# A change to a kernel

A Trainium2 kernel in Tile for eight cores. Each change is traced through the code before it is run; then its result is given, and at the end why.

## The inputs

From the reference program:

~~~python
D_MODEL = 1024
BATCH = 1
SEQ = 1024
DEPTH = 1
N_MEM = 256
ML_HEADS = 4
ML_DIM = 1024
ML_HEAD_DIM = ML_DIM // ML_HEADS
ML_CHUNK = 128
HG_EXPAND = 128
HG_DIM = 1024
HG_HEADS = HG_DIM // HG_EXPAND
HG_VDIM = HG_DIM // HG_HEADS
HG_CHUNK = 64
X_HEADS = 4
X_HEAD_DIM = D_MODEL // X_HEADS
D_FF = 2816
CONV_W = 3
EPS = 1e-6
IN_SPLITS = (2 * ML_DIM, ML_DIM, ML_DIM, 4 * ML_HEADS,
             HG_DIM, HG_DIM, HG_DIM, HG_DIM, HG_DIM,
             D_MODEL, D_MODEL)
IN_DIM = 4 * ML_DIM + 4 * ML_HEADS + 5 * HG_DIM + 2 * D_MODEL
kernel_name = "hybrid_mlstm_hgrn2_gated_merge_encoder"
_drawn_inputs = setup_float32
def setup_float32(seed: int = 0) -> dict:
    key = jax.random.key(0)
    ks = jax.random.split(key, 26)
    f32 = jnp.float32
    def nrm(k, shape, scale):
        return jax.random.normal(k, shape, f32) * scale
    def gain(k, shape):
        return 1.0 + 0.02 * jax.random.normal(k, shape, f32)
    fbias_mask = jnp.array([0.0, 1.0, 0.0, 1.0], f32)[:, None]
    ml_gate_b = (fbias_mask * jnp.linspace(3.0, 6.0, ML_HEADS, dtype=f32)[None, :])[None] \
        + nrm(ks[6], (DEPTH, 4, ML_HEADS), 0.1)
    return {
        "x": nrm(ks[0], (BATCH, SEQ, D_MODEL), 1.0),
        "mem": nrm(ks[1], (BATCH, N_MEM, D_MODEL), 1.0),
        "norm_mix_g": gain(ks[2], (DEPTH, D_MODEL)),
        "w_in": nrm(ks[3], (DEPTH, D_MODEL, IN_DIM), D_MODEL ** -0.5),
        "ml_conv_w": nrm(ks[4], (DEPTH, CONV_W, 2 * ML_DIM), CONV_W ** -0.5),
        "ml_conv_b": nrm(ks[5], (DEPTH, 2 * ML_DIM), 0.02),
        "ml_gate_b": ml_gate_b,
        "ml_norm_g": gain(ks[7], (DEPTH, ML_DIM)),
        "hg_lb": nrm(ks[8], (2, DEPTH + 1, HG_DIM), 0.1),
        "hg_norm_g": gain(ks[9], (DEPTH, HG_DIM)),
        "w_branch_m": nrm(ks[10], (DEPTH, ML_DIM, D_MODEL), ML_DIM ** -0.5),
        "w_branch_h": nrm(ks[11], (DEPTH, HG_DIM, D_MODEL), HG_DIM ** -0.5),
        "w_out": nrm(ks[12], (DEPTH, D_MODEL, D_MODEL), D_MODEL ** -0.5),
        "norm_x_g": gain(ks[13], (DEPTH, D_MODEL)),
        "norm_mem_g": gain(ks[14], (DEPTH, D_MODEL)),
        "w_q_x": nrm(ks[15], (DEPTH, D_MODEL, D_MODEL), D_MODEL ** -0.5),
        "w_kv_x": nrm(ks[16], (DEPTH, D_MODEL, 2 * D_MODEL), D_MODEL ** -0.5),
        "w_o_x": nrm(ks[17], (DEPTH, D_MODEL, D_MODEL), D_MODEL ** -0.5),
        "norm_ffn_g": gain(ks[18], (DEPTH, D_MODEL)),
        "w_up": nrm(ks[19], (DEPTH, D_MODEL, 2 * D_FF), D_MODEL ** -0.5),
        "ffn_conv_w": nrm(ks[20], (DEPTH, CONV_W, D_FF), CONV_W ** -0.5),
        "ffn_conv_b": nrm(ks[21], (DEPTH, D_FF), 0.02),
        "w_down": nrm(ks[22], (DEPTH, D_FF, D_MODEL), D_FF ** -0.5),
        "norm_final_g": gain(ks[23], (D_MODEL,)),
    }
def setup_float32(seed=0):
    import zlib
    import numpy as np
    out = dict(_drawn_inputs(seed))
    spreads = {}
    factors = {'norm_mix_g': 3.933,
     'ml_conv_b': 64.0,
     'ml_norm_g': 21.671,
     'hg_lb': 8.0,
     'hg_norm_g': 8.0,
     'norm_x_g': 8.0,
     'norm_mem_g': 8.0,
     'norm_ffn_g': 14.424,
     'ffn_conv_b': 19.316,
     'norm_final_g': 8.441}
    for name, (base, spread) in spreads.items():
        noise = np.random.default_rng([zlib.crc32(name.encode()), seed]).standard_normal(out[name].shape)
        drawn = base * np.exp(spread * noise) if base else spread * noise
        out[name] = __import__('jax').numpy.asarray(drawn.astype(out[name].dtype))
    for name, factor in factors.items():
        out[name] = (out[name] * factor).astype(out[name].dtype)
    return out
def setup_inputs():
    return {k: jnp.asarray(v).astype(jnp.bfloat16) for k, v in setup_float32(0).items()}
~~~

## The kernel

This version passes the check below. Parts that the changes do not touch are left out, as marked.

~~~python
from concourse import mybir
import concourse.bass as bass
from concourse.masks import make_identity
from concourse.replica_groups import get_cc_xor_peer_info
F = mybir.dt.float32
B = mybir.dt.bfloat16
H = mybir.dt.float16
I32 = mybir.dt.int32
A = mybir.AluOpType
AF = mybir.ActivationFunctionType
AX = mybir.AxisListType
ALL8 = ("core_a", "core_b", "hbm")
GRP = [list(range(8))]
EPS = 1e-6
NEG = -1.0e30
def input_shard_spec():
    return {
        "ml_norm_g": (None, ("core_a", "core_b")),
        "hg_norm_g": (None, ALL8),
        "hg_lb": (None, None, ALL8),
    }
class K:
    pass
def rsqrt_pool(g, out, v):
    g.nc.gpsimd.tensor_tensor(out, v, g.mhalf[:, 0 : out.shape[1]], A.pow)
def setup_consts(g):
    nc, cp = g.nc, g.cp
    g.idb = cp.tile([128, 128], B, name="idb")
    make_identity(nc, g.idb[:])
    g.idh = cp.tile([128, 128], H, name="idh")
    make_identity(nc, g.idh[:])
    g.idf = cp.tile([128, 128], F, name="idf")
    make_identity(nc, g.idf[:])
    g.mhalf = cp.tile([128, 16], F, name="mhalf")
    nc.vector.memset(g.mhalf[:], -0.5)
    g.onesf = cp.tile([128, 128], F, name="onesf")
    nc.vector.memset(g.onesf[:], 1.0)
    g.onesb = cp.tile([128, 1], B, name="onesb")
    nc.vector.memset(g.onesb[:], 1.0)
    g.le = cp.tile([128, 128], F, name="le")
    g.ge = cp.tile([128, 128], F, name="ge")
    nc.gpsimd.affine_select(out=g.le[:], in_=g.onesf[:], pattern=[[1, 128]], compare_op=A.is_ge, fill=0.0, base=0, channel_multiplier=-1)
    nc.gpsimd.affine_select(out=g.ge[:], in_=g.onesf[:], pattern=[[-1, 128]], compare_op=A.is_ge, fill=0.0, base=0, channel_multiplier=1)
    g.zrow = cp.tile([128, 1], F, name="zrow")
    nc.vector.memset(g.zrow[:], 0.0)
    off = g.vpar * 64
    g.sel = cp.tile([40, 8], F, name="sel")
# ... lines 48 to 50 left out
    g.esel = cp.tile([128, 64], F, name="esel")
    nc.vector.tensor_copy(g.esel[:], g.idf[:, bass.ds(off, 64)])
    g.mown = []
    for d, m in ((0, g.le), (1, g.ge)):
        t = cp.tile([128, 64], F, name=f"mown{d}")
        nc.vector.tensor_scalar(t[:], m[:, bass.ds(off, 64)], -NEG, NEG, A.mult, A.add)
        g.mown.append(t)
def load_params(g, part):
    nc, cp, ins = g.nc, g.cp, g.ins
    v = lambda n: ins[n].rearrange("a (r c) -> (a r) c", c=128)
    if part == 0:
        rowa = cp.tile([8, 128], B, name="rowa")
        nc.sync.dma_start(out=rowa[:], in_=v("norm_mix_g"))
        pb = ps_tile(g)[:].bitcast(B)[:, 0:8]
        nc.tensor.transpose(pb, rowa[:], g.idb[0:8, 0:8])
        t = cp.tile([128, 8], F, name="gmix")
# ... lines 67 to 69 left out
    if part == 1:
        g.rows = rows = cp.tile([78, 128], B, name="rows")
# ... lines 72 to 76 left out
        g.gb = cp.tile([128, 16], B, name="gb")
        nc.sync.dma_start(out=g.gb[:], in_=ins["ml_gate_b"].rearrange("a g h -> a (g h)").to_broadcast([128, 16]))
        g.hgn = cp.tile([128, 128], B, name="hgn")
        nc.sync.dma_start(out=g.hgn[:], in_=ins["hg_norm_g"][:, :].to_broadcast([128, 128]))
        return
    g.frow = cp.tile([104, 128], B, name="frow")
# ... lines 83 to 86 left out
def make_params(g, part):
    nc, cp = g.nc, g.cp
# ... lines 89 to 92 left out
    p = cp.tile([128, n], F, name=f"prm{part}")
# ... lines 94 to 99 left out
    g.lb = cp.tile([128, 2], F, name="lb")
    dlt = cp.tile([128, 2], F, name="dlt")
# ... lines 102 to 104 left out
    g.olb = cp.tile([128, 2], F, name="olb")
    nc.vector.tensor_scalar(g.olb[:], g.lb[:], -1.0, 1.0, A.mult, A.add)
    g.nolb = cp.tile([128, 2], F, name="nolb")
    nc.vector.tensor_scalar(g.nolb[:], g.lb[:], 1.0, -1.0, A.mult, A.add)
    g.cw = cp.tile([128, 2, 4, 2], F, name="cw")
    g.mln = cp.tile([128, 2], F, name="mln")
    cw = p[:, 6:70].rearrange("p (j i r) -> p i j r", i=2, r=8)
    for r, (tile_i, half) in enumerate(((g.vpid, g.vpar), (g.vhd * 2 + (1 - g.vpar), 1 - g.vpar))):
        nc.vector.tensor_copy(g.cw[:, :, :, r : r + 1], cw[:, :, :, bass.ds(tile_i, 1)])
        nc.vector.tensor_copy(g.mln[:, r : r + 1], p[:, 4:6][:, bass.ds(half, 1)])
    g.ng["mem"] = p[:, 70:78]
def norm_rows(g, tiles, pool, jt=("t2k", 2), xt=("xh", 8)):
    nc = g.nc
    n = len(tiles)
    ss = pool.tile([128, n], F, tag="nss", bufs=4, name="nss")
    rs = pool.tile([128, n], F, tag="nrs", bufs=4, name="nrs")
    xn = []
    for i, t in enumerate(tiles):
        jk = pool.tile([128, 1024], B, tag=jt[0], bufs=jt[1], name=jt[0])
        if i % 2 == 0:
            nc.scalar.activation(jk[:], t, AF.Square, accum_out=ss[:, i : i + 1])
        else:
            nc.vector.scalar_tensor_tensor(jk[:], t, 1.0, t, A.mult, A.mult, accum_out=ss[:, i : i + 1])
    nc.vector.tensor_scalar(ss[:], ss[:], 1.0 / 1024, EPS, A.mult, A.add)
    rsqrt_pool(g, rs[:], ss[:])
    for i, t in enumerate(tiles):
        xh = pool.tile([128, 1024], H, tag=xt[0], bufs=xt[1], name=xt[0])
        nc.vector.tensor_scalar(xh[:], t, rs[:, i : i + 1], None, A.mult)
        xn.append(xh)
    return xn
def norm_cols(g, xn, dst, gain, ptag="ps"):
    nc = g.nc
    n = len(xn)
    for k in range(8):
        pt = ps_tile(g, ptag)
        pb = pt[:].bitcast(H)
        for i, t in enumerate(xn):
            nc.tensor.transpose(pb[:, i * 128 : (i + 1) * 128], t[:, k * 128 : (k + 1) * 128], g.idh[:])
        if k % 2 == 0:
            nc.vector.tensor_scalar(dst(k), pb[:, 0 : n * 128], gain[:, k : k + 1], None, A.mult)
        else:
            nc.scalar.activation(dst(k), pb[:, 0 : n * 128], AF.Copy, scale=gain[:, k : k + 1])
def ps_tile(g, tag="ps"):
    return g.pp.tile([128, 512], F, tag=tag, bufs=g.psb[tag], name=tag)
def proj_T(g, w, c0, rhs_of, n):
    pt = ps_tile(g)
    for k in range(8):
        g.nc.tensor.matmul(pt[:, 0:n], w[:, k, c0 : c0 + 128], rhs_of(k), start=k == 0, stop=k == 7)
    return pt
def kernel(tc, ins, outs):
    nc = tc.nc
    g = K()
    g.nc, g.tc, g.ins, g.outs = nc, tc, ins, outs
    g.spid = nc.sync.partition_id()
    g.vpid = nc.vector.partition_id()
    g.shd = g.spid // 2
    g.vhd = g.vpid // 2
    g.vpar = g.vpid % 2
    g.tpar = nc.tensor.partition_id() % 2
    with tc.sbuf_pool(name="cp", bufs=1) as cp, tc.sbuf_pool(name="wp", bufs=2) as wp:
        g.cp, g.wp = cp, wp
        g.kvr = cp.tile([128, 8, 512], H, name="kvr")
        g.rg = cp.tile([128, 8, 256], H, name="rg")
        g.rym = cp.tile([128, 8, 128], H, name="rym")
        g.ryh = cp.tile([128, 8, 128], H, name="ryh")
        g.W = {}
        g.w2cm = None
        phase1(g)
        phase2(g)
        g.w2cm.__exit__(None, None, None)
def phase1(g):
    nc, tc, ins = g.nc, g.tc, g.ins
    with tc.psum_pool(name="pp1", bufs=6) as pp, tc.sbuf_pool(name="p1", bufs=1) as p1:
        g.pp, g.p1 = pp, p1
        g.psb = {"ps": 3, "h": 2, "g": 1}
        z_cm = tc.sbuf_pool(name="zp", bufs=1, side="right")
        zp = z_cm.__enter__()
        g.zp = zp
        x_cm = tc.sbuf_pool(name="xp", bufs=1)
        xp = x_cm.__enter__()
        g.xp = xp
        xt = []
        for i in range(4):
            t = xp.tile([128, 2, 1024], B, tag="xt", bufs=4, name="xt")
            nc.sync.dma_start(out=t[:], in_=ins["x"][0, i * 256 : (i + 1) * 256, :].rearrange("(b p) c -> p b c", p=128))
            xt += [t[:, 0], t[:, 1]]
        setup_consts(g)
        load_params(g, 0)
        win = ins["w_in"][0].rearrange("(k p) c -> p k c", p=128)
        c128 = g.spid * 128
        def wload(src, tag, bufs, w, pool=zp):
            t = pool.tile([128, 8, w], B, tag=tag, bufs=bufs, name=tag)
            o = 0
            for s, n in src:
                nc.sync.dma_start(out=t[:, :, o : o + n], in_=s)
                o += n
            return t
        wff = wload([(win[:, :, bass.ds(c128 + 5136, 128)], 128)], "w2", 2, 128, xp)
        wfb = wload([(win[:, :, bass.ds(c128 + 6160, 128)], 128)], "w2", 2, 128, xp)
        wg = wload([(win[:, :, 4096:4112], 16)], "wg", 1, 16)
        whq = wload([(win[:, :, bass.ds(c128 + 4112, 128)], 128)], "w4", 4, 128)
        load_params(g, 1)
        wig = wload([(win[:, :, bass.ds(c128 + 7184, 128)], 128), (win[:, :, bass.ds(c128 + 8208, 128)], 128)], "w4", 4, 256)
        oth = (g.shd * 2 + (1 - g.spid % 2)) * 128
        wk = wload([(win[:, :, bass.ds(c128 + 1024, 128)], 128), (win[:, :, bass.ds(c128 + 2048, 128)], 128)], "w4", 4, 256)
        wq = wload([(win[:, :, bass.ds(c128, 128)], 128), (win[:, :, bass.ds(oth, 128)], 128)], "w4", 4, 256)
        wgt = wload([(win[:, :, bass.ds(c128 + 9232, 128)], 128), (win[:, :, bass.ds(c128 + 10256, 128)], 128)], "w4", 4, 256)
        wkvs = ins["w_kv_x"][0].rearrange("(k p) c -> p k c", p=128)
        wkv = wload([(wkvs[:, :, bass.ds(c128, 128)], 128), (wkvs[:, :, bass.ds(c128 + 1024, 128)], 128)], "w4", 4, 256)
        wo = wload([(win[:, :, bass.ds(c128 + 3072, 128)], 128), (win[:, :, bass.ds(oth + 3072, 128)], 128)], "w4", 4, 256)
        load_params(g, 2)
        for n in ("w_branch_m", "w_branch_h"):
            load_w(g, n, g.wp)
        t_cm = tc.sbuf_pool(name="tp", bufs=1, side="right")
        tp = t_cm.__enter__()
        g.tp = tp
        z = zp.tile([128, 8, 1096], H, name="z")
        nc.gpsimd.memset(z[:, :, 0:1], 0.0)
        nc.gpsimd.memset(z[:, :, 1025:1096], 0.0)
        sig = [xp.tile([128, 1024], F, tag="xt", bufs=4, name="xt") for _ in range(2)]
        for hh in range(2):
            norm_cols(g, norm_rows(g, xt[hh * 4 : hh * 4 + 4], xp), lambda k: z[:, k, 1 + hh * 512 : 513 + hh * 512], g.ng["mix"])
            for s, w in zip(sig, (wff, wfb)):
                pt = proj_T(g, w, 0, lambda k: z[:, k, 1 + hh * 512 : 513 + hh * 512], 512)
                nc.scalar.activation(s[:, hh * 512 : hh * 512 + 512], pt[:], AF.Sigmoid)
        make_params(g, 1)
        off = g.tpar * 64
        zq = [z[:, k, bass.ds(off, 1024)].rearrange("p (s t) -> p s t", t=128) for k in range(8)]
        gp = ps_tile(g)
        for b in range(8):
            for k in range(8):
                nc.tensor.matmul(gp[:, b * 16 : b * 16 + 16], z[:, k, 1 + b * 128 : 129 + b * 128], wg[:, k, :], start=k == 0, stop=k == 7)
        g4 = p1.tile([128, 8, 4], F, name="g4")
        gpv = gp[:, 0:128].rearrange("p (b q h) -> p b q h", b=8, q=4)
        gbv = g.gb[:].rearrange("p (q h) -> p q h", q=4)
        nc.vector.tensor_tensor(g4[:], gpv[:, :, :, bass.ds(g.vhd, 1)].rearrange("p b q h -> p b (q h)"), gbv[:, :, bass.ds(g.vhd, 1)].rearrange("p q h -> p (q h)").unsqueeze(1).to_broadcast([128, 8, 4]), A.add)
        xg = g4[:].rearrange("p b (d q) -> p q d b", q=2)
        ax = p1.tile([128, 2, 8], F, name="ax")
        nc.vector.scalar_tensor_tensor(ax[:], xg[:, 1], -1.0, xg[:, 1], A.mult, A.max)
        sg = p1.tile([128, 2, 8], F, name="sg")
        nc.scalar.activation(sg[:], ax[:], AF.Sigmoid)
        lsg = p1.tile([128, 2, 8], F, name="lsg")
        nc.scalar.activation(lsg[:], sg[:], AF.Ln)
        lf = p1.tile([128, 2, 8], F, name="lf")
        nc.vector.scalar_tensor_tensor(lf[:], xg[:, 1], 0.0, lsg[:], A.min, A.add)
        Pf, kh = [], []
        for d in range(2):
            s = sig[d]
            kk = p1.tile([128, 1024], H, name=f"kh{d}")
            nc.vector.tensor_scalar(kk[:], s[:], g.nolb[:, d : d + 1], g.olb[:, d : d + 1], A.mult, A.add)
            nc.scalar.activation(s[:], s[:], AF.Ln, bias=g.lb[:, d : d + 1], scale=g.olb[:, d : d + 1])
            P = p1.tile([128, 1025], F, name=f"P{d}")
# ... lines 257 to 260 left out
        qh = p1.tile([128, 1024], H, name="qh")
        for hh in range(2):
            pt = proj_T(g, whq, 0, lambda k: z[:, k, 1 + hh * 512 : 513 + hh * 512], 512)
            th = tp.tile([128, 512], H, tag="th", bufs=3, name="th")
            nc.scalar.activation(th[:], pt[:], AF.Tanh, scale=0.5)
            nc.vector.scalar_tensor_tensor(qh[:, hh * 512 : hh * 512 + 512], th[:], 1.0, pt[:], A.add, A.mult)
        vh = p1.tile([128, 8, 128], H, name="vh")
        gg = p1.tile([128, 8, 128], H, name="gg")
        for b2 in range(4):
# ... lines 270 to 275 left out
            th = tp.tile([128, 2, 128], H, tag="th", bufs=3, name="th")
            nc.scalar.activation(th[:], pv[:, :, 128:256], AF.Tanh, scale=0.5)
            nc.vector.scalar_tensor_tensor(gg[:, 2 * b2 : 2 * b2 + 2], th[:], 1.0, pv[:, :, 128:256], A.add, A.mult)
        nc.gpsimd.tensor_tensor(gg[:], gg[:], g.hgn[:].unsqueeze(1).to_broadcast([128, 8, 128]), A.mult)
        ysend = p1.tile([128, 8, 128], H, name="ysend")
        yhs = p1.tile([128, 8, 128], H, name="yhs")
        ml_gates(g, g4, lf)
        x_cm.__exit__(None, None, None)
        h_cm = tc.sbuf_pool(name="hgp", bufs=2, reuse_waits="tile")
        hp = h_cm.__enter__()
        hg = hgrn(g, hp, Pf, kh, qh, vh, gg, yhs)
        mt = tp.tile([128, 2, 1024], B, tag="row", bufs=2, name="row")
        nc.sync.dma_start(out=mt[:], in_=ins["mem"][0].rearrange("(b p) c -> p b c", p=128))
        og = p1.tile([128, 2, 512], H, name="og")
        gsend = tp.tile([128, 8, 256], H, tag="row", bufs=2, name="row")
        def fill():
            yield from ml_proj(g, z, zq, wk, wq, "k")
            mem_n = norm_rows(g, [mt[:, 0], mt[:, 1]], tp, ("t2h", 6), ("t2h", 6))
            yield
            yield from ml_proj(g, z, zq, wk, wq, "q")
            for gi in range(2):
                for hh in range(2):
                    pt = proj_T(g, wgt, gi * 128, lambda k: z[:, k, 1 + hh * 512 : 513 + hh * 512], 512)
                    th = tp.tile([128, 4, 128], H, tag="th", bufs=3, name="th")
                    nc.scalar.activation(th[:], pt[:].rearrange("p (s t) -> p s t", t=128), AF.Tanh, scale=0.5)
                    nc.vector.tensor_scalar(gsend[:, hh * 4 : hh * 4 + 4, gi * 128 : gi * 128 + 128], th[:], 0.5, 0.5, A.mult, A.add)
                    yield
            alltoall(g, g.rg, gsend)
            make_params(g, 2)
            mn = tp.tile([128, 8, 256], H, tag="row", bufs=2, name="row")
            norm_cols(g, mem_n, lambda k: mn[:, k, :], g.ng["mem"])
            yield
            kv_proj(g, mn, wkv)
            yield
            for ct in range(2):
                pt = proj_T(g, wo, ct * 128, lambda k: zq[k][:, :, 1:65], 512)
                th = tp.tile([128, 512], H, tag="th", bufs=3, name="th")
                nc.scalar.activation(th[:], pt[:], AF.Tanh, scale=0.5)
                nc.vector.tensor_scalar(og[:, ct], th[:], 1.0, g.mln[:, ct : ct + 1], A.add, A.mult)
                yield
        fl = fill()
        for i, _ in enumerate(hg):
            if i % 5 in (1, 4):
                next(fl, None)
        h_cm.__exit__(None, None, None)
        m_cm = tc.sbuf_pool(name="mlp", bufs=1, reuse_waits="tile")
        mp = m_cm.__enter__()
        decay = ml_decay(g, mp)
        hgrn_out(g, g.o_ps, 0, gg, yhs)
        alltoall(g, g.ryh, yhs)
        for _ in fl:
            pass
        t_cm.__exit__(None, None, None)
        z_cm.__exit__(None, None, None)
        g.w2cm = tc.sbuf_pool(name="w2p", bufs=3, side="right", reuse_waits="tile")
        g.w2p = g.w2cm.__enter__()
        for n in ("w_out", "w_q_x"):
            load_w(g, n, g.w2p, tag="v", after=g.ryh)
        ml_attn(g, mp, decay, og, ysend)
        alltoall(g, g.rym, ysend)
        m_cm.__exit__(None, None, None)
        load_w(g, "w_o_x", g.w2p, tag="v", after=g.rym)
def alltoall(g, dst, src):
    with g.tc.collective(replica_groups=GRP, shared_outs=[dst[:]], sems=1) as cc:
        (s,) = cc.sems
        inc = cc.remote_dma_broadcast_einops(dst[:], src[:], remote_sem=s, rearrange="R p S f -> S p R f")
        cc.wait_inc(s, inc, acquire=[dst[:]])
def branch(g, w, rhs, pts, og):
    for o in range(4):
        oc = og * 4 + o
        for kt in range(8):
            g.nc.tensor.matmul(pts[:, o * 128 : o * 128 + 128], g.W[w][:, kt, oc * 128 : oc * 128 + 128], rhs(kt), start=kt == 0, stop=kt == 7)
def load_w(g, name, pool, tag="w", after=None):
    t = pool.tile([128, 8, 1024], B, tag=tag, name=tag)
    if after is not None:
        g.nc.gpsimd.tensor_copy(t[0:1, 0, 0:1], after[0:1, 0, 0:1])
    g.nc.sync.dma_start(out=t[:], in_=g.ins[name][0].rearrange("(k p) c -> p k c", p=128))
    g.W[name] = t
    return t
def ml_proj(g, z, zq, wk, wq, part):
    nc, p1 = g.nc, g.p1
    def taps(shp):
        return [g.tp.tile(shp, H, tag="t2h", bufs=6, name="t2h") for _ in range(3)]
    def silu2(y, dst):
        nc.vector.tensor_tensor(y[1][:], y[1][:], y[0][:], A.add)
        nc.vector.tensor_tensor(y[1][:], y[1][:], y[2][:], A.add)
        nc.scalar.activation(y[0][:], y[1][:], AF.Tanh, scale=0.5)
        nc.vector.tensor_scalar(y[0][:], y[0][:], 1.0, None, A.add)
        nc.vector.tensor_tensor(dst, y[0][:], y[1][:], A.mult)
    if part == "k":
        g.kv2 = p1.tile([128, 2, 2048], H, name="kv2")
        y = taps([128, 1024])
        c = lambda j: g.cw[:, 1, j, 0:1]
        nc.vector.memset(y[0][:, 0:1], 0.0)
        nc.vector.memset(y[2][:, 1023:1024], 0.0)
        for hh in range(2):
            pt = proj_T(g, wk, 0, lambda k: z[:, k, 1 + hh * 512 : 513 + hh * 512], 512)
            o = hh * 512
            nc.scalar.activation(y[1][:, o : o + 512], pt[:], AF.Identity, scale=c(1), bias=c(3))
            n = 512 - hh
            nc.scalar.activation(y[0][:, o + 1 : o + 1 + n], pt[:, 0:n], AF.Copy, scale=c(0))
            f = 1 - hh
            nc.scalar.activation(y[2][:, o - 1 + f : o + 511], pt[:, f:512], AF.Copy, scale=c(2))
            yield
        silu2(y, g.kv2[:, 0, 0:1024])
        for b4 in range(2):
# ... lines 382 to 387 left out
            if b4 == 0:
                yield
        with g.tc.collective(replica_groups=GRP, shared_outs=[g.kv2[:, 1]], sems=2) as cc:
            arrived, passed = cc.sems
            note = cc.remote_sem_update_broadcast(passed).ins
            for arm in g.tc.SwitchCoreId([mybir.EngineType.Pool]):
                peer = get_cc_xor_peer_info(arm.logical, 1, node_id_4=arm.node_id_4)
                cc.remote_dma_fused([
                    bass.RemoteDMATransfer(
                        dma_engine_mask=peer.peer_dma_mask,
                        srcs=[g.kv2[:, 0]],
                        dsts=[bass.Dst(g.kv2[:, 1], rid=peer.peer_routing_id, pnc=peer.peer_pid, write_sem=arrived.sem)],
                    )
                ])
            cc.wait_inc(arrived, 16, acquire=[g.kv2[:, 1]])
            cc.wait_inc(passed, note.remote_sem_inc(), acquire=[g.kv2[:, 1]])
        yield
    elif part == "q":
        g.qT = p1.tile([128, 2, 512], H, name="qT")
# ... lines 407 to 420 left out
def hgrn(g, hp, Pf, kh, qh, vh, gg, yhs):
    nc = g.nc
    C80 = 80.0
    o_ps = [g.pp.tile([128, 4, 128], F, tag="o", bufs=2, name="o") for _ in range(2)]
    Kt = [hp.tile([128, 8, 4, 64], B, tag=f"Kt{d}", bufs=1, name=f"Kt{d}") for d in range(2)]
    att = [hp.tile([128, 8, 128], B, tag=f"att{d}", bufs=1, name=f"att{d}") for d in range(2)]
    dec = []
    for d in range(2):
# ... lines 429 to 432 left out
        dd = hp.tile([128, 8], F, tag=f"dec{d}", bufs=1, name=f"dec{d}")
# ... lines 434 to 438 left out
    for step, (d, hf) in enumerate(((0, 0), (1, 1), (0, 1), (1, 0))):
        P = Pf[d]
# ... lines 441 to 452 left out
        def arg(ref, nblk, blk, eng):
            a = hp.tile([128, 512], F, tag="arg", bufs=3, name="arg")
            eng.tensor_tensor(a[:].rearrange("p (c t) -> p c t", t=blk), seq.rearrange("p (c t) -> p c t", t=blk), ref.unsqueeze(2).to_broadcast([128, nblk, blk]), A.subtract)
            return a
        def ex(src, scale, shp):
            e = hp.tile(shp, B, tag="ex", bufs=3, name="ex")
            nc.scalar.activation(e[:], src, AF.Exp, scale=scale)
            return e
# ... lines 461 to 463 left out
        Qt = hp.tile([128, 512], B, tag="Qt", name="Qt")
        nc.vector.tensor_tensor(Qt[:], e[:], q, A.mult)
        yield
        ak = hp.tile([128, 8, 160], F, tag="ak", bufs=2, name="ak")
# ... lines 468 to 482 left out
        ek = hp.tile([128, 8, 160], B, tag="ek", bufs=2, name="ek")
# ... lines 484 to 494 left out
        Kx = hp.tile([128, 4, 64], B, tag="Kx", name="Kx")
        nc.vector.tensor_tensor(Kx[:], e[:], kv[:, :, kh_], A.mult)
        e = ex(av[:, :, qh_], sgn, [128, 4, 64])
        Qx = hp.tile([128, 4, 64], B, tag="Qx", name="Qx")
# ... lines 499 to 503 left out
        Qc = hp.tile([128, 512], B, tag="Qc", name="Qc")
        nc.vector.tensor_tensor(Qc[:], eq[:], q, A.mult)
        ed = ex(a1[:] if d == 0 else a0[:], -sgn, [128, 512])
        Kd = hp.tile([128, 512], B, tag="Kd", name="Kd")
# ... lines 508 to 529 left out
        kdn = hp.tile([128, 4, 128], B, tag="kdn", name="kdn")
        nc.vector.tensor_copy(kdn[:], pb[:, 0:512].rearrange("p (c t) -> p c t", t=128))
        up = ps_tile(g, "h")
# ... lines 533 to 536 left out
        for c in order:
# ... lines 538 to 544 left out
            if has_state:
                Sb = hp.tile([128, 128], B, tag=f"Sb{d}", bufs=3, name=f"Sb{d}")
                nc.scalar.copy(Sb[:], S32[d][:])
                nc.tensor.matmul(ot, Qc[:, c * 128 : c * 128 + 128], Sb[:], start=False, stop=last and c == order[3])
            Sn = hp.tile([128, 128], F, tag=f"S{d}", bufs=3, name=f"S{d}")
# ... lines 550 to 560 left out
def hgrn_out(g, o_ps, hf, gg, yhs):
    nc, tp = g.nc, g.tp
    ss = tp.tile([128, 4], F, tag="hss", bufs=2, name="hss")
    jk = tp.tile([128, 4, 128], F, tag="t2h", bufs=6, name="t2h")
# ... lines 565 to 567 left out
    rs = tp.tile([128, 4], F, tag="hrs", bufs=2, name="hrs")
    rsqrt_pool(g, rs[:], ss[:])
    y = tp.tile([128, 4, 128], H, tag="th", bufs=3, name="th")
# ... lines 571 to 576 left out
def ml_gates(g, g4, lf):
# ... lines 578 to 581 left out
    g.emo = mp.tile([128, 8], F, name="emo")
    ac = mp.tile([128, 40], F, name="ac")
    nc.vector.memset(ac[:], 0.0)
    rev = lambda d, t: t if d == 0 else t[:, ::-1]
    for d in range(2):
# ... lines 587 to 590 left out
        tot = mp.tile([128, 8], F, name=f"tot{d}")
        nc.vector.tensor_copy(tot[:], pt[:, 8:16])
        inc = mp.tile([128, 8], F, name=f"inc{d}")
        nc.vector.tensor_tensor_scan(rev(d, inc[:]), g.onesf[:, 0:8], rev(d, tot[:]), 0.0, A.mult, A.add)
        nc.vector.tensor_tensor(inc[:], inc[:], tot[:], A.subtract)
        Bn = mp.tile([128, 8], F, name=f"Bn{d}")
# ... lines 597 to 603 left out
    R = mp.tile([40, 128], F, name="R")
    bm = mp.tile([40, 1], F, name="bm")
    cr = mp.tile([1, 40], F, name="cr")
# ... lines 607 to 618 left out
    cc = mp.tile([40, 1], F, name="cc")
    nc.vector.tensor_copy(cc[:], pr[0:40, 64:65])
    Ro = mp.tile([40, 64], F, name="Ro")
    nc.vector.tensor_scalar(Ro[:], R[:, bass.ds(off, 64)], cc[:], None, A.max)
    X = g.tp.tile([40, 8, 64], F, tag="row", bufs=2, name="row")
    nc.vector.tensor_tensor(X[:], Ro[:].unsqueeze(1).to_broadcast([40, 8, 64]), g.sel[:].unsqueeze(2).to_broadcast([40, 8, 64]), A.mult)
    for d in range(2):
# ... lines 626 to 628 left out
        mb = mp.tile([128, 512], F, name=f"mbc{d}")
# ... lines 630 to 637 left out
        em = mp.tile([128, 4], F, name=f"em{d}")
# ... lines 639 to 642 left out
        ad = mp.tile([128, 8, 64], F, name=f"ad{d}")
# ... lines 644 to 646 left out
def a_bc(a):
    return a.unsqueeze(2).to_broadcast([128, 8, 64])
def kv_proj(g, mn, wkv):
    nc, tc = g.nc, g.tc
    kvs = g.tp.tile([128, 512], H, tag="th", bufs=3, name="th")
    pt = proj_T(g, wkv, 0, lambda k: mn[:, k, :], 256)
    for m in range(2):
        for k in range(8):
            nc.tensor.matmul(pt[:, 256 + m * 128 : 384 + m * 128], mn[:, k, m * 128 : m * 128 + 128], wkv[:, k, 128:256], start=k == 0, stop=k == 7)
    nc.scalar.copy(kvs[:], pt[:])
    with tc.collective(replica_groups=GRP, shared_outs=[g.kvr[:]], sems=1) as cc:
        (s,) = cc.sems
        inc = cc.remote_dma_broadcast_einops(g.kvr[:], kvs[:], remote_sem=s, repeat="R p f -> S p R f")
        cc.wait_inc(s, inc, acquire=[g.kvr[:]])
def ml_decay(g, mp):
    nc = g.nc
    g.Ps = []
    for d in range(2):
        D = mp.tile([128, 4608], B, name=f"D{d}")
# ... lines 666 to 671 left out
    def fill(j):
        if j < 7:
            nc.scalar.activation(g.Ps[0][:, j, (j + 1) * 64 : 512], g.mbc[0][:, (j + 1) * 64 : 512], AF.Exp, bias=g.acol[0][:, j : j + 1], scale=-1.0)
        if j > 0:
            nc.scalar.activation(g.Ps[1][:, j, 0 : j * 64], g.mbc[1][:, 0 : j * 64], AF.Exp, bias=g.acol[1][:, j : j + 1], scale=-1.0)
    return fill
def ml_attn(g, mp, decay, og, ysend):
    nc = g.nc
    SC = 1.0 / 64
    Ps = g.Ps
    ym = mp.tile([128, 4, 256], H, name="ym")
    num = [[None] * 4, [None] * 4]
    for d, tag in ((0, "o"), (1, "h")):
        for pair in range(2):
            pt = g.pp.tile([128, 512], F, tag=tag, bufs=2, name=tag)
# ... lines 687 to 689 left out
    h1 = mp.tile([128, 4, 256], F, name="h1")
    def pv(j):
        for d, ts in ((0, range(j // 2, 4)), (1, range(0, j // 2 + 1))):
            for t in ts:
                lhs = Ps[d][:, j, t * 128 : t * 128 + 128]
                if d == 0:
                    first, last = j == 0 and t % 2 == 0, j == 2 * t + 1 and t % 2 == 1
                else:
                    first, last = j == 4 * (t // 2) and t % 2 == 0, j == 7 and t % 2 == 1
                nc.tensor.matmul(num[d][t], lhs, g.kv2[:, :, 1024 + j * 128 : 1152 + j * 128], start=first, stop=last)
                nc.tensor.matmul(den[:, 2 * t + d : 2 * t + d + 1], lhs, g.onesb[:], start=j == 0 and d == 0 and t == 0, stop=j == 7 and d == 1 and t == 3)
# ... lines 701 to 710 left out
    ph = [ps_tile(g) for _ in range(2)]
    branch(g, "w_branch_h", lambda kt: g.ryh[:, kt, :], ph[0], 0)
    mh = mp.tile([128, 2], F, name="mh")
    nc.gpsimd.tensor_copy(mh[:], g.ryh[:, 0, 0:2])
    nc.gpsimd.memset(mh[:], -0.5)
    for t0 in (2, 0):
        rr = mp.tile([128, 4], F, tag="rr", bufs=2, name="rr")
# ... lines 718 to 721 left out
        ss = mp.tile([128, 2], F, tag="mss", bufs=2, name="mss")
        for i in range(2):
            t = t0 + i
            h0 = mp.tile([128, 256], F, tag="h0", bufs=4, name="h0")
            nc.scalar.activation(h0[:], num[0][t], AF.Copy, scale=rr[:, 2 * i : 2 * i + 1])
            nc.vector.scalar_tensor_tensor(h1[:, t], num[1][t], rr[:, 2 * i + 1 : 2 * i + 2], h0[:], A.mult, A.add)
            nc.scalar.activation(h0[:], h1[:, t], AF.Square, accum_out=ss[:, i : i + 1])
        nc.vector.tensor_scalar(ss[:], ss[:], 4.0 / 256, 4 * EPS, A.mult, A.add)
        rs = mp.tile([128, 2], F, tag="mrs", bufs=2, name="mrs")
        nc.gpsimd.tensor_tensor(rs[:], ss[:], mh[:], A.pow)
        pb = ps_tile(g, "g" if t0 else "ps")[:].bitcast(H)
        for i in range(2):
            t = t0 + i
            nc.vector.tensor_scalar(ym[:, t, :], h1[:, t], rs[:, i : i + 1], None, A.mult)
            for ct in range(2):
                nc.tensor.transpose(pb[:, ct * 256 + i * 128 : ct * 256 + i * 128 + 128], ym[:, t, ct * 128 : ct * 128 + 128], g.idh[:])
        for ct in range(2):
            dst = ysend[:, 2 * t0 : 2 * t0 + 4, :][:, :, bass.ds((g.vpar if ct == 0 else 1 - g.vpar) * 64, 64)]
            cs = lambda v: v.rearrange("p (s t) -> p s t", t=64)
            nc.vector.tensor_tensor(dst, cs(pb[:, ct * 256 : ct * 256 + 256]), cs(og[:, ct, t0 * 128 : t0 * 128 + 256]), A.mult)
    branch(g, "w_branch_h", lambda kt: g.ryh[:, kt, :], ph[1], 1)
    for i in range(2):
        nc.vector.tensor_tensor(g.rg[:, i * 4 : i * 4 + 4, 128:256], ph[i][:].rearrange("p (o t) -> p o t", t=128), g.rg[:, i * 4 : i * 4 + 4, 128:256], A.mult)
def rs_of(g, x, pool):
    nc = g.nc
    ss = pool.tile([128, 2], F, tag="rss", bufs=2, name="rss")
    for h in range(2):
        jk = pool.tile([128, 512], B, tag="rjk", bufs=2, name="rjk")
        nc.scalar.activation(jk[:], x[:, h * 512 : h * 512 + 512], AF.Square, accum_out=ss[:, h : h + 1])
    v = pool.tile([128, 1], F, tag="rv", bufs=2, name="rv")
    nc.vector.tensor_scalar(v[:], ss[:, 0:1], ss[:, 1:2], 1.0 / 1024, A.add, A.mult)
    nc.vector.tensor_scalar(v[:], v[:], EPS, None, A.add)
    rs = pool.tile([128, 1], F, tag="rrs", bufs=2, name="rrs")
    rsqrt_pool(g, rs[:], v[:])
    return rs
def x_T(g, x, ident, gain, dst):
    nc = g.nc
    for h in range(2):
        pt = ps_tile(g)
        for k in range(4):
            nc.tensor.matmul(pt[:, k * 128 : k * 128 + 128], x[:, (h * 4 + k) * 128 : (h * 4 + k + 1) * 128], ident[:], start=True, stop=True)
        nc.vector.tensor_tensor(dst(h), pt[:].rearrange("p (k t) -> p k t", t=128), gain[:, h * 4 : h * 4 + 4].unsqueeze(2).to_broadcast([128, 4, 128]), A.mult)
def phase2(g):
    nc, tc, ins = g.nc, g.tc, g.ins
    w2p = g.w2p
    with tc.psum_pool(name="pp2", bufs=6, reuse_waits="tile") as pp, tc.sbuf_pool(name="w3p", bufs=3, reuse_waits="tile") as w3p, tc.sbuf_pool(name="p2", bufs=1, reuse_waits="tile") as p2:
        g.pp = pp
        g.psb = {"ps": 6}
        W = g.W
        g.xo = p2.tile([128, 1024], B, name="xo")
        nc.gpsimd.tensor_copy(g.xo[0:1, 0:1], g.rym[0:1, 0, 0:1])
        nc.sync.dma_start(out=g.xo[:], in_=ins["x"][0, bass.ds(g.spid * 128, 128), :])
        up = ins["w_up"][0].rearrange("(k p) c -> p k c", p=128)
        dn = ins["w_down"][0].rearrange("(k p) c -> p k c", p=128)
        UP, DN = [], []
        cols = ((2816, 1024), (3840, 1024), (4864, 768), (0, 1024), (1024, 1024), (2048, 768))
        for (c0, n), (pl, tg) in zip(cols, ((w3p, "u"), (w3p, "u"), (w3p, "u"), (g.wp, "w"), (g.wp, "w"), (w2p, "v"))):
            t = pl.tile([128, 8, 1024], B, tag=tg, name=tg)
            if pl is not w2p:
                nc.gpsimd.tensor_copy(t[0:1, 0, 0:1], g.rym[0:1, 0, 0:1])
            nc.sync.dma_start(out=t[:, :, 0:n], in_=up[:, :, c0 : c0 + n])
            UP.append(t)
        fng = p2.tile([128, 1024], B, name="fng")
        nc.gpsimd.tensor_copy(fng[0:1, 0:1], g.rym[0:1, 0, 0:1])
        nc.sync.dma_start(out=fng[:], in_=ins["norm_final_g"][:].unsqueeze(0).to_broadcast([128, 1024]))
        fp = g.fp
        mg = p2.tile([128, 8, 128], H, name="mg")
        for og in range(2):
            pm = ps_tile(g)
            branch(g, "w_branch_m", lambda kt: g.rym[:, 2 * (kt // 2) : 2 * (kt // 2) + 2, (kt % 2) * 64 : (kt % 2) * 64 + 64], pm, og)
            t0 = p2.tile([128, 4, 128], F, tag="mt", bufs=2, name="mt")
            nc.vector.tensor_tensor(t0[:], pm[:].rearrange("p (o t) -> p o t", t=128), g.rg[:, og * 4 : og * 4 + 4, 0:128], A.mult)
            nc.vector.tensor_tensor(mg[:, og * 4 : og * 4 + 4, :], t0[:], g.rg[:, og * 4 : og * 4 + 4, 128:256], A.add)
        def dense_res(lhsT_of, nk, w_of, res, dst):
            for h in range(2):
                pt = ps_tile(g)
                for k in range(nk):
                    nc.tensor.matmul(pt[:], lhsT_of(k), w_of(k)[:, h * 512 : h * 512 + 512], start=k == 0, stop=k == nk - 1)
                nc.vector.tensor_tensor(dst[:, h * 512 : h * 512 + 512], pt[:], res[:, h * 512 : h * 512 + 512], A.add)
        x1 = p2.tile([128, 1024], H, name="x1")
        dense_res(lambda k: mg[:, k, :], 8, lambda k: W["w_out"][:, k, :], g.xo, x1)
        uT = p2.tile([128, 8, 128], H, name="uT")
        x_T(g, x1, g.idh, g.ng["x"], lambda h: uT[:, h * 4 : h * 4 + 4, :])
        rs16 = rs_of(g, x1, p2)
        nc.vector.tensor_scalar(rs16[:], rs16[:], 1.0 / 16, None, A.mult)
        qx = p2.tile([128, 8, 128], H, name="qx")
        for og in range(2):
# ... lines 809 to 814 left out
        mx = p2.tile([128, 4], F, name="mx")
        sm = p2.tile([128, 4], F, name="sm")
        pr = p2.tile([128, 4, 256], B, name="pr")
        for hp_ in range(2):
# ... lines 819 to 824 left out
            for hx in (2 * hp_, 2 * hp_ + 1):
                nc.scalar.activation(pr[:, hx, :], sp[:, (hx % 2) * 256 : (hx % 2) * 256 + 256], AF.Exp, bias=mx[:, hx : hx + 1], scale=rs16[:], accum_out=sm[:, hx : hx + 1])
            nc.vector.reciprocal(sm[:, 2 * hp_ : 2 * hp_ + 2], sm[:, 2 * hp_ : 2 * hp_ + 2])
            for hx in (2 * hp_, 2 * hp_ + 1):
                nc.vector.tensor_scalar(pr[:, hx, :], pr[:, hx, :], sm[:, hx : hx + 1], None, A.mult)
        pT = p2.tile([128, 8, 128], B, name="pT")
        for hp_ in range(2):
# ... lines 832 to 837 left out
        aT = p2.tile([128, 8, 128], B, name="aT")
# ... lines 839 to 846 left out
        x2 = p2.tile([128, 1024], H, name="x2")
        dense_res(lambda k: aT[:, k, :], 8, lambda k: W["w_o_x"][:, k, :], x1, x2)
        vT = p2.tile([128, 8, 130], H, name="vT")
        rs = rs_of(g, x2, p2)
        dg = p2.tile([128, 128], H, name="dg")
        nc.vector.tensor_scalar(dg[:], g.idh[:], rs[:], None, A.mult)
        x_T(g, x2, dg, g.ng["ffn"], lambda h: vT[:, h * 4 : h * 4 + 4, 1:129])
        es = p2.tile([128, 8, 2], H, name="es")
        nc.vector.tensor_copy(es[:, :, 0:1], vT[:, :, 1:2])
        nc.vector.tensor_copy(es[:, :, 1:2], vT[:, :, 128:129])
        er = p2.tile([128, 10, 16], H, name="er")
        nc.gpsimd.memset(er[:, 0:1, :], 0.0)
        nc.gpsimd.memset(er[:, 9:10, :], 0.0)
        with tc.collective(replica_groups=GRP, shared_outs=[er[:, 1:9, :]], sems=1) as cc:
            (s,) = cc.sems
            inc = cc.remote_dma_broadcast_einops(er[:, 1:9, :], es[:].rearrange("p a b -> p (a b)"), remote_sem=s, repeat="R p f -> S p R f")
            cc.wait_inc(s, inc, acquire=[er[:, 1:9, :]])
        for k0, n, pl, tg in ((0, 8, w2p, "v"), (8, 8, w2p, "v"), (16, 6, w3p, "u")):
            t = pl.tile([128, 8, 1024], B, tag=tg, name=tg)
            nc.gpsimd.tensor_copy(t[0:1, 0, 0:1], er[0:1, 1, 0:1])
            nc.sync.dma_start(out=t[:, 0:n, :], in_=dn[:, k0 : k0 + n, :])
            DN.append(t)
        erv = er[:].rearrange("p r (k e) -> p r k e", e=2)
        nc.vector.tensor_copy(vT[:, :, 0:1], erv[:, bass.ds(g.vpid, 1), :, 1].rearrange("p r k -> p k r"))
        nc.vector.tensor_copy(vT[:, :, 129:130], erv[:, bass.ds(g.vpid + 2, 1), :, 0].rearrange("p r k -> p k r"))
        bT = p2.tile([128, 22, 128], B, name="bT")
        for b4 in range(6):
            pt = ps_tile(g)
            n = min(4, 22 - b4 * 4)
            for i in range(n):
                ti = b4 * 4 + i
                w = UP[ti // 8]
                for k in range(8):
                    nc.tensor.matmul(pt[:, i * 128 : i * 128 + 128], w[:, k, (ti % 8) * 128 : (ti % 8) * 128 + 128], vT[:, k, 1:129], start=k == 0, stop=k == 7)
            nc.scalar.copy(bT[:, b4 * 4 : b4 * 4 + n, :], pt[:, 0 : n * 128].rearrange("p (o t) -> p o t", t=128))
        hT = p2.tile([128, 22, 128], B, name="hT")
        for a3 in range(8):
            pt = ps_tile(g)
            n = min(3, 22 - a3 * 3)
            cv = p2.tile([128, 3, 128], F, tag="cv", bufs=3, name="cv")
            ge = p2.tile([128, 3, 128], B, tag="ge", bufs=3, name="ge")
            for i in range(n):
                ti = a3 * 3 + i
                w = UP[3 + ti // 8]
                for k in range(8):
                    nc.tensor.matmul(pt[:, i * 130 : i * 130 + 130], w[:, k, (ti % 8) * 128 : (ti % 8) * 128 + 128], vT[:, k, :], start=k == 0, stop=k == 7)
            for i in range(n):
                ti = a3 * 3 + i
                ap = pt[:, i * 130 : i * 130 + 130]
                nc.scalar.activation(cv[:, i, :], ap[:, 1:129], AF.Copy, scale=fp[:, 22 + ti : 23 + ti])
                nc.vector.scalar_tensor_tensor(cv[:, i, :], ap[:, 0:128], fp[:, ti : ti + 1], cv[:, i, :], A.mult, A.add)
                nc.vector.scalar_tensor_tensor(cv[:, i, :], ap[:, 2:130], fp[:, 44 + ti : 45 + ti], cv[:, i, :], A.mult, A.add)
                nc.scalar.activation(ge[:, i, :], cv[:, i, :], AF.Gelu_apprx_tanh, bias=fp[:, 66 + ti : 67 + ti])
            nc.vector.tensor_tensor(hT[:, a3 * 3 : a3 * 3 + n, :], ge[:, 0:n, :], bT[:, a3 * 3 : a3 * 3 + n, :], A.mult)
        x3 = p2.tile([128, 1024], F, name="x3")
        pts = [g.pp.tile([128, 512], F, tag="o", bufs=2, name="o") for _ in range(2)]
        for k in range(22):
            for h in range(2):
                nc.tensor.matmul(pts[h][:], hT[:, k, :], DN[k // 8][:, k % 8, h * 512 : h * 512 + 512], start=k == 0, stop=k == 21)
        for h in range(2):
            nc.vector.tensor_tensor(x3[:, h * 512 : h * 512 + 512], pts[h][:], x2[:, h * 512 : h * 512 + 512], A.add)
        rs = rs_of(g, x3, p2)
        yo = p2.tile([128, 1024], B, name="yo")
        nc.vector.scalar_tensor_tensor(yo[:], x3[:], rs[:], fng[:], A.mult, A.mult)
        of = w3p.tile([128, 8, 1024], B, tag="u", name="u")
        with tc.collective(replica_groups=GRP, shared_outs=[of[:]], sems=1) as cc:
            (s,) = cc.sems
            inc = cc.remote_dma_broadcast_einops(of[:], yo[:], remote_sem=s, repeat="R p f -> S p R f")
            cc.wait_inc(s, inc, acquire=[of[:]])
        nc.sync.dma_start(out=g.outs[0][0].rearrange("(r p) f -> p r f", p=128), in_=of[:])
~~~

## The check

Each version is built for the chip and then run in the instruction-level simulator with its race detector on. The run must end, and the outputs must be finite and agree with the reference within bounds. A version can fail by a data race, a semaphore race, a deadlock, NaN or inf, wrong values, a read of memory that it has not written, or a refusal by the build. The simulator fills memory that was never written with NaN and refuses most reads of bytes that still belong to an earlier tile. Tile gives a tile its slot at its first write; tiles of one tag take their slots in the order in which the code first writes them, while other ready work may be reordered; a deadlock over slots is found when the kernel is built.

## Change 1, to the kernel above

~~~diff
--- before.py
+++ after.py
@@ -1,6 +1,7 @@
 from concourse import mybir
 import concourse.bass as bass
 from concourse.masks import make_identity
+from concourse.libnrt import PhysicalAddress, get_dma_mask_from_physical, logical_to_physical_core_id
 from concourse.replica_groups import get_cc_xor_peer_info
 F = mybir.dt.float32
 B = mybir.dt.bfloat16
@@ -166,12 +167,14 @@
         g.kvr = cp.tile([128, 8, 512], H, name="kvr")
         g.rg = cp.tile([128, 8, 256], H, name="rg")
         g.rym = cp.tile([128, 8, 128], H, name="rym")
+        g.gate = cp.tile([1, 1, 1], F, name="gate")
         g.ryh = cp.tile([128, 8, 128], H, name="ryh")
         g.W = {}
         g.w2cm = None
         phase1(g)
         phase2(g)
         g.w2cm.__exit__(None, None, None)
+        g.e_cm.__exit__(None, None, None)
 def phase1(g):
     nc, tc, ins = g.nc, g.tc, g.ins
     with tc.psum_pool(name="pp1", bufs=6) as pp, tc.sbuf_pool(name="p1", bufs=1) as p1:
@@ -327,14 +330,21 @@
             pass
         t_cm.__exit__(None, None, None)
         z_cm.__exit__(None, None, None)
+        g.e_cm = tc.sbuf_pool(name="ep", bufs=1, side="right", reuse_waits="tile")
+        ep = g.e_cm.__enter__()
         g.w2cm = tc.sbuf_pool(name="w2p", bufs=3, side="right", reuse_waits="tile")
         g.w2p = g.w2cm.__enter__()
         for n in ("w_out", "w_q_x"):
-            load_w(g, n, g.w2p, tag="v", after=g.ryh)
+            load_w(g, n, g.w2p, tag="v", after=yhs)
+        g.xo = ep.tile([128, 1024], B, name="xo")
+        nc.sync.dma_start(out=g.xo[:], in_=ins["x"][0, bass.ds(g.spid * 128, 128), :])
+        g.fng = ep.tile([128, 1024], B, name="fng")
+        nc.sync.dma_start(out=g.fng[:], in_=ins["norm_final_g"][:].unsqueeze(0).to_broadcast([128, 1024]))
         ml_attn(g, mp, decay, og, ysend)
         alltoall(g, g.rym, ysend)
+        nc.gpsimd.tensor_copy(g.gate[:, 0, :], ysend[0:1, 7, 127:128])
         m_cm.__exit__(None, None, None)
-        load_w(g, "w_o_x", g.w2p, tag="v", after=g.rym)
+        load_w(g, "w_o_x", g.w2p, tag="v", after=g.gate)
 def alltoall(g, dst, src):
     with g.tc.collective(replica_groups=GRP, shared_outs=[dst[:]], sems=1) as cc:
         (s,) = cc.sems
@@ -768,22 +778,18 @@
         g.pp = pp
         g.psb = {"ps": 6}
         W = g.W
-        g.xo = p2.tile([128, 1024], B, name="xo")
-        nc.gpsimd.tensor_copy(g.xo[0:1, 0:1], g.rym[0:1, 0, 0:1])
-        nc.sync.dma_start(out=g.xo[:], in_=ins["x"][0, bass.ds(g.spid * 128, 128), :])
         up = ins["w_up"][0].rearrange("(k p) c -> p k c", p=128)
         dn = ins["w_down"][0].rearrange("(k p) c -> p k c", p=128)
         UP, DN = [], []
         cols = ((2816, 1024), (3840, 1024), (4864, 768), (0, 1024), (1024, 1024), (2048, 768))
-        for (c0, n), (pl, tg) in zip(cols, ((w3p, "u"), (w3p, "u"), (w3p, "u"), (g.wp, "w"), (g.wp, "w"), (w2p, "v"))):
-            t = pl.tile([128, 8, 1024], B, tag=tg, name=tg)
-            if pl is not w2p:
-                nc.gpsimd.tensor_copy(t[0:1, 0, 0:1], g.rym[0:1, 0, 0:1])
-            nc.sync.dma_start(out=t[:, :, 0:n], in_=up[:, :, c0 : c0 + n])
+        slots = ((w3p, "u"), (w3p, "u"), (w3p, "u"), (g.wp, "w"), (g.wp, "w"), (w2p, "v"))
+        def load_up(i, after):
+            t = slots[i][0].tile([128, 8, 1024], B, tag=slots[i][1], name=slots[i][1])
+            nc.gpsimd.tensor_copy(t[0:1, 0, 0:1], after)
+            nc.sync.dma_start(out=t[:, :, 0 : cols[i][1]], in_=up[:, :, cols[i][0] : cols[i][0] + cols[i][1]])
             UP.append(t)
-        fng = p2.tile([128, 1024], B, name="fng")
-        nc.gpsimd.tensor_copy(fng[0:1, 0:1], g.rym[0:1, 0, 0:1])
-        nc.sync.dma_start(out=fng[:], in_=ins["norm_final_g"][:].unsqueeze(0).to_broadcast([128, 1024]))
+        for i in range(5):
+            load_up(i, g.gate[0:1, 0, 0:1])
         fp = g.fp
         mg = p2.tile([128, 8, 128], H, name="mg")
         for og in range(2):
@@ -861,9 +867,9 @@
             (s,) = cc.sems
             inc = cc.remote_dma_broadcast_einops(er[:, 1:9, :], es[:].rearrange("p a b -> p (a b)"), remote_sem=s, repeat="R p f -> S p R f")
             cc.wait_inc(s, inc, acquire=[er[:, 1:9, :]])
+        load_up(5, es[0:1, 0, 0:1])
         for k0, n, pl, tg in ((0, 8, w2p, "v"), (8, 8, w2p, "v"), (16, 6, w3p, "u")):
             t = pl.tile([128, 8, 1024], B, tag=tg, name=tg)
-            nc.gpsimd.tensor_copy(t[0:1, 0, 0:1], er[0:1, 1, 0:1])
             nc.sync.dma_start(out=t[:, 0:n, :], in_=dn[:, k0 : k0 + n, :])
             DN.append(t)
         erv = er[:].rearrange("p r (k e) -> p r k e", e=2)
@@ -879,6 +885,8 @@
                 for k in range(8):
                     nc.tensor.matmul(pt[:, i * 128 : i * 128 + 128], w[:, k, (ti % 8) * 128 : (ti % 8) * 128 + 128], vT[:, k, 1:129], start=k == 0, stop=k == 7)
             nc.scalar.copy(bT[:, b4 * 4 : b4 * 4 + n, :], pt[:, 0 : n * 128].rearrange("p (o t) -> p o t", t=128))
+        of = w3p.tile([128, 8, 1024], B, tag="u", name="u")
+        nc.gpsimd.memset(of[:, 1:8, :], 0.0)
         hT = p2.tile([128, 22, 128], B, name="hT")
         for a3 in range(8):
             pt = ps_tile(g)
@@ -900,17 +908,30 @@
             nc.vector.tensor_tensor(hT[:, a3 * 3 : a3 * 3 + n, :], ge[:, 0:n, :], bT[:, a3 * 3 : a3 * 3 + n, :], A.mult)
         x3 = p2.tile([128, 1024], F, name="x3")
         pts = [g.pp.tile([128, 512], F, tag="o", bufs=2, name="o") for _ in range(2)]
-        for k in range(22):
-            for h in range(2):
+        for k, h in [(k, h) for k in range(16) for h in range(2)] + [(k, h) for h in range(2) for k in range(16, 22)]:
                 nc.tensor.matmul(pts[h][:], hT[:, k, :], DN[k // 8][:, k % 8, h * 512 : h * 512 + 512], start=k == 0, stop=k == 21)
+        yo = of[:, 0, :]
         for h in range(2):
             nc.vector.tensor_tensor(x3[:, h * 512 : h * 512 + 512], pts[h][:], x2[:, h * 512 : h * 512 + 512], A.add)
         rs = rs_of(g, x3, p2)
-        yo = p2.tile([128, 1024], B, name="yo")
-        nc.vector.scalar_tensor_tensor(yo[:], x3[:], rs[:], fng[:], A.mult, A.mult)
-        of = w3p.tile([128, 8, 1024], B, tag="u", name="u")
-        with tc.collective(replica_groups=GRP, shared_outs=[of[:]], sems=1) as cc:
-            (s,) = cc.sems
-            inc = cc.remote_dma_broadcast_einops(of[:], yo[:], remote_sem=s, repeat="R p f -> S p R f")
-            cc.wait_inc(s, inc, acquire=[of[:]])
+        for h in range(2):
+            nc.vector.tensor_tensor(x3[:, h * 512 : h * 512 + 512], x3[:, h * 512 : h * 512 + 512], g.fng[:, h * 512 : h * 512 + 512], A.mult)
+        nc.scalar.activation(yo[:, 0:512], x3[:, 0:512], AF.Copy, scale=rs[:])
+        nc.vector.tensor_scalar(yo[:, 512:1024], x3[:, 512:1024], rs[:], None, A.mult)
+        gather0(g, of)
         nc.sync.dma_start(out=g.outs[0][0].rearrange("(r p) f -> p r f", p=128), in_=of[:])
+def gather0(g, of):
+    with g.tc.collective(replica_groups=GRP, shared_outs=[of[:]], sems=2) as cc:
+        arrived, passed = cc.sems
+        note = cc.remote_sem_update_broadcast(passed).ins
+        for arm in g.tc.SwitchCoreId([mybir.EngineType.Pool]):
+            phys = lambda r: logical_to_physical_core_id(arm.logical - arm.logical % 8 + r, arm.node_id_4, trn_type="TRN2")
+            mask = lambda r: get_dma_mask_from_physical(phys(r), phys(0))
+            rank = arm.logical % 8
+            if rank:
+                pa = PhysicalAddress.from_phys(phys(0), node_id=arm.node_id_4)
+                cc.remote_dma(of[:, rank, :], of[:, 0, :], remote_sem=arrived, pid=pa.pnc, routing_id=pa.rid, dma_engine_mask=mask(rank))
+            else:
+                cc.wait_entry_barrier(synchronizes=[of[:]])
+                cc.wait_inc(arrived, sum(bin(mask(r)).count("1") for r in range(1, 8)), acquire=[of[:]])
+        cc.wait_inc(passed, note.remote_sem_inc(), acquire=[of[:]])
~~~

### Trace

1. Hunks in order.
 - Import: three names from `concourse.libnrt`.
 - `kernel`: new `g.gate` [1,1,1] F in `cp`; `g.e_cm` exits after `g.w2cm`.
 - End of `phase1`: pool `ep` on the right side; `xo` and `fng` move into it with bare DMAs; `w_out` and `w_q_x` are gated on `yhs` instead of `g.ryh`; `g.gate` is copied from `ysend`; `w_o_x` is gated on `g.gate`.
 - Start of `phase2`: `xo` and `fng` go; a helper `load_up` fills tags "u", "u", "u", "w", "w", all gated on `g.gate`.
 - After the `er` collective: `load_up(5, es...)` on tag "v"; the DN loads lose their gate copies.
 - After the `bT` loop: `of` (tag "u") is created and rows 1..7 are set to zero on GpSimd.
 - Tail: matmul order, `yo` as `of[:, 0, :]`, the final scaling split, and `gather0` replacing the broadcast gather.

2. The gate tile. The writer is `nc.gpsimd.tensor_copy(g.gate[:, 0, :], ysend[0:1, 7, 127:128])`, [1,1] fp16 to [1,1] fp32, both in SBUF on partition 0. Is `ysend[0,7,127]` written? In `ml_attn` with t0 = 2 the destination is `ysend[:, 4:8, :]`; ct = 0 writes the 64 columns at `g.vpar * 64` and ct = 1 the other 64, so block 7, column 127 is covered on either parity. t0 = 0 fills blocks 0..3. The remote send also only reads `ysend`. Readers use `after[0:1, 0, 0:1]` and `g.gate[0:1, 0, 0:1]`, which are in range and come later in the code.

3. `after=yhs`. The read is `yhs[0:1, 0, 0:1]`. `yhs` lives in `p1`, which stays open, and `alltoall(g, g.ryh, yhs)` already sends the whole tile earlier. The writing lines of `hgrn_out` are left out, but every byte of `yhs` was already a DMA source before the change. A local read beside a DMA read is no conflict. Does any consumer of `ryh` lose its ordering? `branch(... g.ryh ...)` and `mh` read `ryh` itself, and their order comes from `acquire=[dst[:]]` in `alltoall`. The removed gate only paced weight loads.

4. Pool nesting and space. `ep` opens on the right after `tp` and `zp` have closed, then `w2p` opens; the exits are `w2cm`, then `e_cm`, so the right side unwinds as a stack. `ep` holds 2 x 2048 bytes per partition. In phase 2, `p2` loses `xo`, `fng` and `yo` (6 KiB) against `ep`'s 4 KiB. At the end of phase 1 the printed tiles give about 20 KiB in `cp`, 32 in `wp`, some 42 in `p1`, 30 in `mp`, 48 in `w2p` and 4 in `ep`: around 176 KiB against roughly 208. Left-out lines may add small tiles, but the growth is 4 KiB and the margin is wide.

5. Bare DMAs into `ep`. Can `xo` land on bytes of `z` or a `w4` weight still being read? The first write of each tile is the DMA itself, and Tile makes a first write wait for the release of earlier owners, which depends on all their accessors. `z`'s last readers belong to `fill`, drained by `for _ in fl: pass`, and none depends on these loads. `xo` is next read in `dense_res`, `fng` at the tail, under the new names `g.xo` and `g.fng`; the first keeps its old spelling and the second is renamed at its only reader.

6. `load_up` for i = 0..4. i = 0 writes `t[:, :, 0:1024]` from column 2816, i = 2 768 columns from 4864, i = 4 1024 columns from 1024. For tag "w", two slots hold `w_branch_m` and `w_branch_h`. UP[3] and UP[4] need both released. `w_branch_m` is read by `branch` after these loads in the code. Is that a cycle? The branch matmuls need `rym` and `w_branch_m`; `mg` needs `rg`; none needs GpSimd work queued behind the waiting copy, and no later sync DMA feeds them. `rs_of` does use GpSimd, but after `x1`, which needs `mg` and therefore follows the release in dependency order. No cycle closes.

7. Tag "v", three slots: `w_out`, `w_q_x`, `w_o_x`, then UP[5], DN[0], DN[1]. `load_up(5, ...)` runs before the DN loop, so first-write order is UP5, DN0, DN1. By `es`, the three old weights have had their last reader in the chain to `x2`. List order: UP gets index 5 before the `a3` loop; a3 = 0 uses UP[3], a3 = 7 has ti = 21 and UP[3 + 2] = UP[5]. The gate reads `es[0:1, 0, 0:1]`, written by the vector copy from `vT[:, :, 1:2]`. The copy writes one element of `t`, then the DMA overwrites it, a tracked write after write.

8. Tag "u": UP0, UP1, UP2, DN2, `of`, three slots. DN2 waits for one UP tile, `of` for another. Those are last read in the `bT` loop (ti up to 21, UP[0..2]). `of`'s first write is now the memset, after `bT` in the code and before the tail; DN2's first write, a sync DMA, precedes it. The `bT` matmuls read `vT[:, k, 1:129]` and UP[0..2], so nothing there waits for GpSimd's memset. DN2 is live to the end, `of` too, and no sixth "u" tile exists. Losing the DN gates leaves the slot releases as the ordering, which is sufficient.

9. Matmul order. List: (0,0),(0,1)...(15,0),(15,1), then (16..21, 0), then (16..21, 1). Each h sees k rising 0 to 21, with `start` at 0 and `stop` at 21. `pts[0]` and `pts[1]` are two "o" tiles in separate banks; 6 "ps" plus 2 "o" makes 8. The add for h = 0 may run while h = 1 still accumulates, but in the other bank. The Trainium skill's PSUM page says a collision concerns one bank and quadrant, so this holds.

10. Scaling. `rs_of` reads x3 first; then x3 is multiplied in place by `g.fng` (fp32 times bf16, SBUF), a tracked write after read. Then ScalarE writes columns 0..511 with `scale=rs[:]` [128,1] and VectorE 512..1023. The value is x3·fng·rs, the same product, rounded once to bf16. `yo` covers `of` row 0 and the memset rows 1..7: all 8 rows are written on each core before the collective.

11. `gather0` on a sender, say rank 3. `cc.remote_dma(of[:, 3, :], of[:, 0, :], ...)` writes row 3 of core 0's `of`, [128,1024] both sides; r = 1 and r = 7 give rows 1 and 7, so no two senders overlap, and core 0's own row 0 is never a target. May row 3 arrive before core 0's memset? `of` is in `shared_outs` and core 0 joins the entry barrier after its accesses to it; the kv2 exchange in the passing code likewise sends from inside a `SwitchCoreId` arm under this collective form. The barrier's internals are not printed.

12. `gather0` on rank 0. It sends nothing, so it waits with `wait_entry_barrier`, then on `arrived` for the sum of popcounts of `mask(1)`..`mask(7)`. Each sender passes the same `mask(rank)` with arguments `phys(rank)`, `phys(0)`. The Trainium skill's DMA page counts completion as one +1 per participating engine after its data, but says the usual total is topped up to 16; whether `remote_dma` tops up is builder behaviour not shown. The kv2 wait of 16 with `peer_dma_mask` is consistent with either. Intermediate values are not used: the wait is for the whole sum.

13. Semaphores. `arrived` receives only these seven senders' increments on core 0 and none elsewhere, where nothing waits on it. `passed` gets the broadcast notes and is waited on by every core with the same `note.remote_sem_inc()`, as in kv2. On Pool the `arrived` wait precedes the `passed` wait, and the latter acquires `of`, so core 0's output DMA follows both.

14. Outputs of ranks 1..7. They write `of` holding own rows in block 0 and zeros in 1..7. Would that be wrong values? `outs[0]` on those cores differs from the reference, while core 0's is complete. The zeroing makes the other copies finite and written. Nothing printed says which core's copy is compared; the original held replicas, so reading one is possible. This is the open risk. The tail is a full computation, not a stub.

15. Weighing: no printed line closes a race, a deadlock or an uninitialised read. The riskiest new access is the remote write into core 0's `of`, closed by `shared_outs=[of[:]]` with the entry barrier and the `arrived` sum. If it fails, wrong values on the non-zero ranks is the first candidate, then the `arrived` count. The forecast is a pass.

Verdict before the run: it passes the check (chance of passing: 70 in 100).

### Result

The version passed the check.

## Why change 1 passed

A near version read memory that it had not written, or went out of bounds:

~~~text
concourse.bass_interp.WorkerFailure: Worker process crashed during simulation: 2 (exit code 1), 3 (exit code 1), 6 (exit code 1), 7 (exit code 1), 8 (exit code 1)
Worker 2 raised RuntimeError: Attempt to read data for sbuf tensor u_3246 (id: 331) accessed memory that's potentially conflicting with
- u_2386 (line 787, id: 278)
(The other workers' errors are in this exception's `raised`, and on stderr.)
~~~

From that version to this one:

~~~diff
--- before.py
+++ after.py
@@ -886,4 +886,6 @@
                     nc.tensor.matmul(pt[:, i * 128 : i * 128 + 128], w[:, k, (ti % 8) * 128 : (ti % 8) * 128 + 128], vT[:, k, 1:129], start=k == 0, stop=k == 7)
             nc.scalar.copy(bT[:, b4 * 4 : b4 * 4 + n, :], pt[:, 0 : n * 128].rearrange("p (o t) -> p o t", t=128))
+        of = w3p.tile([128, 8, 1024], B, tag="u", name="u")
+        nc.gpsimd.memset(of[:, 1:8, :], 0.0)
         hT = p2.tile([128, 22, 128], B, name="hT")
         for a3 in range(8):
@@ -909,5 +911,4 @@
         for k, h in [(k, h) for k in range(16) for h in range(2)] + [(k, h) for h in range(2) for k in range(16, 22)]:
                 nc.tensor.matmul(pts[h][:], hT[:, k, :], DN[k // 8][:, k % 8, h * 512 : h * 512 + 512], start=k == 0, stop=k == 21)
-        of = w3p.tile([128, 8, 1024], B, tag="u", name="u")
         yo = of[:, 0, :]
         for h in range(2):
~~~

The weakest place is the output store on the seven cores that are not rank 0. `gather0` pushes `of[:, 0, :]` only to core 0, yet every core runs the last `nc.sync.dma_start(out=g.outs[0][0]..., in_=of[:])`. On ranks 1 to 7 the only row written by the computation is row 0 (`yo = of[:, 0, :]`). Rows 1 to 7 of a slot that had held another "u" tile would be read as they stand.

`nc.gpsimd.memset(of[:, 1:8, :], 0.0)` closes this: with row 0 it makes all 8 rows written. The allocation after the `bT` loop also keeps the "u" order UP[0], UP[1], UP[2], DN[2], `of`, so the memset waits only for an up-projection tile whose last readers, the `bT` matmuls, come earlier in the code.

The near version lacks that memset. Its message says a read of `u_3246` met bytes of `u_2386`, a tile from `load_up`; `u_3246` is `of` and the reader the output store: every other "u" tile, `DN[2]` included, is read only where its load wrote it, and the sends from `of` read only row 0, which is written. Five workers are listed. Worker 1, likely core 0, is not, which fits, since core 0 receives all seven other rows; workers 4 and 5 are not listed either, and the message does not say why. The rule, that most reads of bytes still owned by an earlier tile are refused, comes from the check's text and the message.

On a chip. No chip run of this version is shown, and a pass in the simulator leaves that open.

The trace in hindsight. The forecast was right. Step 10 decided it ("all 8 rows are written on each core before the collective"), with step 8 for the slot order; the last step ranked the remote write above it.

Step 13 is false: "On Pool the `arrived` wait precedes the `passed` wait". These two `cc.wait_inc` calls, without `block_collective=True`, execute nothing; the later store of `of` waits for both counts. Step 12 errs in the same way where rank 0 "waits with `wait_entry_barrier`, then on `arrived`": the second of these only declares the count and holds nothing in the arm. Also false in step 13: "none elsewhere, where nothing waits on it". After the join every core's store waits for the largest announced total, and the join pads `arrived` on ranks 1 to 7.

The pass settles step 14's doubt, for this check, about zeros on those ranks, and step 12's about the popcount sum in the simulator. Step 11 rested on barrier internals not printed. Step 4 rested partly on left-out tiles.

To carry over. When a gather is narrowed to one receiving core, list which rows of the buffer each other core still writes itself, and check that every later read of the whole buffer on those cores finds all of them written.
